# A change to a kernel

A Trainium2 kernel in Tile for eight cores. Each change is traced through the code before it is run; then its result is given, and at the end why.

## The inputs

From the reference program:

~~~python
D_MODEL = 1024
BATCH = 1
SEQ = 1024
DEPTH = 1
POOL_WIDTH = 512
POOL_WINDOWS = (2, 4, 8, 16)
N_POOL_GROUPS = len(POOL_WINDOWS)
POOL_GROUP = POOL_WIDTH // N_POOL_GROUPS
N_Q_HEADS = 8
N_KV_HEADS = 2
HEAD_DIM = 64
Q_GROUP = N_Q_HEADS // N_KV_HEADS
Q_WIDTH = N_Q_HEADS * HEAD_DIM
KV_WIDTH = N_KV_HEADS * HEAD_DIM
WINDOW = 128
BLOCK = 128
N_BRANCHES = 2
IN_WIDTH = POOL_WIDTH + Q_WIDTH + 2 * KV_WIDTH + N_BRANCHES * D_MODEL
D_FF = ((8 * D_MODEL + 3 * 256 - 1) // (3 * 256)) * 256
EPS = 1e-6
kernel_name = "hybrid_pool_swa_gated_encoder"
_drawn_inputs = setup_float32
def setup_float32(seed: int = 0) -> dict:
    key = jax.random.key(0)
    ks = jax.random.split(key, 16)
    f32 = jnp.float32
    def dense(k, shape, fan_in):
        return jax.random.normal(k, shape, f32) * (fan_in ** -0.5)
    def gain(k, shape):
        return 1.0 + 0.05 * jax.random.normal(k, shape, f32)
    return {
        "x": jax.random.normal(ks[0], (BATCH, SEQ, D_MODEL), f32),
        "norm_mix": gain(ks[1], (DEPTH, D_MODEL)),
        "w_in": dense(ks[2], (DEPTH, D_MODEL, IN_WIDTH), D_MODEL),
        "w_pool_group": dense(ks[3], (DEPTH, N_POOL_GROUPS, POOL_GROUP, POOL_GROUP), POOL_GROUP),
        "pool_scale": gain(ks[4], (DEPTH, POOL_WIDTH)),
        "sink": 0.5 * jax.random.normal(ks[5], (DEPTH, N_Q_HEADS), f32),
        "w_pool_branch": dense(ks[6], (DEPTH, POOL_WIDTH, D_MODEL), POOL_WIDTH),
        "w_attn_branch": dense(ks[7], (DEPTH, Q_WIDTH, D_MODEL), Q_WIDTH),
        "w_out": dense(ks[8], (DEPTH, D_MODEL, D_MODEL), D_MODEL),
        "norm_ffn": gain(ks[9], (DEPTH, D_MODEL)),
        "w_ffn_gate": dense(ks[10], (DEPTH, D_MODEL, D_FF), D_MODEL),
        "w_ffn_up": dense(ks[11], (DEPTH, D_MODEL, D_FF), D_MODEL),
        "w_ffn_down": dense(ks[12], (DEPTH, D_FF, D_MODEL), D_FF),
        "norm_final": gain(ks[13], (D_MODEL,)),
    }
def setup_float32(seed=0):
    import zlib
    import numpy as np
    out = dict(_drawn_inputs(seed))
    spreads = {}
    factors = {'sink': 8.0}
    for name, (base, spread) in spreads.items():
        noise = np.random.default_rng([zlib.crc32(name.encode()), seed]).standard_normal(out[name].shape)
        drawn = base * np.exp(spread * noise) if base else spread * noise
        out[name] = __import__('jax').numpy.asarray(drawn.astype(out[name].dtype))
    for name, factor in factors.items():
        out[name] = (out[name] * factor).astype(out[name].dtype)
    return out
def setup_inputs():
    return {k: jnp.asarray(v).astype(jnp.bfloat16) for k, v in setup_float32(0).items()}
~~~

## The kernel

This version passes the check below. Parts that the changes do not touch are left out, as marked.

~~~python
import numpy as np
import ml_dtypes
import concourse.bass as bass
import concourse.tile as tile
from concourse import mybir
from concourse.libnrt import (
    PhysicalAddress,
    get_dma_mask_from_physical,
    logical_to_physical_core_id,
)
from concourse.kernels.custom_comms.operand import DstId, remote_transfer
from concourse.masks import make_identity
BF = mybir.dt.bfloat16
F32 = mybir.dt.float32
ACT = mybir.ActivationFunctionType
ALU = mybir.AluOpType
NODE = 128
EPS = 1e-6
NEG = -1.0e30
def input_shard_spec():
    h = "hbm"
    return {
        "w_pool_group": (None, h, None, None),
        "pool_scale": (None, h),
        "sink": (None, h),
        "w_pool_branch": (None, None, h),
        "w_attn_branch": (None, None, h),
# ... lines 28 to 34 stand in the diff
    a = np.arange(128)[:, None]
    c = np.arange(384)[None, :]
    ad = np.abs(a - c + 128)
    for r in range(8):
        for i in range(2):
            kpos = (r // 2 * 2 + i - 1) * 128 + c
            ok = (ad <= 128) & (kpos >= 0) & (kpos < 1024)
            out[r, :, i, :] = np.where(ok, -ad * 2.0 ** (-4 * (r % 2)), NEG)
    return out.astype(ml_dtypes.bfloat16)
def pool_tables():
    win = (2, 4, 8, 16)
    main = np.zeros((8, 128, 2, 2, 256), np.float32)
    halo = np.zeros((8, 32, 2, 256), np.float32)
    for r in range(8):
        pair, par = r // 2, r % 2
        for g in range(2):
            w = win[2 * par + g]
            for tl in range(256):
                t = 256 * pair + tl
                lo, hi = max(t - w // 2, 0), min(t + w // 2, 1024)
                for s in range(lo, hi):
                    sl = s - 256 * pair
                    v = 1.0 / (hi - lo) - (1.0 if s == t else 0.0)
                    if 0 <= sl < 256:
                        main[r, sl % 128, sl // 128, g, tl] = v
                    elif sl < 0:
                        halo[r, sl + 16, g, tl] = v
# ... lines 62 to 67 stand in the diff
def kernel(tc, ins, outs):
    nc = tc.nc
    out = outs[0]
    x = ins["x"][0].rearrange("(b p) d -> b p d", p=128)
    w_in = ins["w_in"][0].rearrange("(ko p) n -> p ko n", p=128)
    from contextlib import ExitStack
    with ExitStack() as es:
        sb = es.enter_context(tc.sbuf_pool(name="sb", bufs=1))
        work = es.enter_context(tc.sbuf_pool(name="work", bufs=2))
        junk = es.enter_context(tc.sbuf_pool(name="junk", bufs=1))
        pp = es.enter_context(tc.tile_pool(name="pp", bufs=8, space=bass.MemoryType.PSUM))
        es.enter_context(tc.manual_schedule())
        mixes = ExitStack()
        scp = mixes.enter_context(tc.sbuf_pool(name="scp", bufs=8))
        mx = mixes.enter_context(tc.sbuf_pool(name="mx", bufs=1))
        def ps(shape, dt=F32):
            return pp.tile(shape, dt, tag="ps", name="ps")
        kv_r = sb.tile([128, 2, 192], BF, name="kv_r")
        zh = sb.tile([32, 256], BF, name="zh")
# ... lines 87 to 98 stand in the diff
        wq = mx.tile([128, 8, 256], BF, name="wq")
        wkv = mx.tile([128, 8, 128], BF, name="wkv")
        for arm in tc.SwitchCoreId([mybir.EngineType.SP], n=NODE):
            r = arm.logical % 8
            b0 = r // 2 * 2
            q0 = 512 + r % 2 * 256
            k0 = 1024 + r % 2 * 64
            nc.sync.dma_start(xs[0][:], x[b0])
            nc.sync.dma_start(grow[:], ins["norm_mix"][0].rearrange("(ko p) -> ko p", p=128))
            nc.sync.dma_start(xs[1][:], x[b0 + 1])
            for k in (slice(0, 4), slice(4, 8)):
# ... lines 110 to 112 left out
        nc.sync.dma_start(grow2[0:8, :], ins["norm_ffn"][0].rearrange("(ko p) -> ko p", p=128))
        nc.sync.dma_start(grow2[8:10, :], ins["pool_scale"][0].rearrange("(g p) -> g p", p=128))
        pid = nc.sync.partition_id()
        par = pid % 2
        H = (slice(0, 512), slice(512, 1024))
        queue = []
        loads = []
        def after(ins_, name):
            tc.add_manual_dep(
# ... lines 122 to 124 left out
                reason="short load queue",
            )
        def load(dst, src, cap=4):
            d = nc.sync.dma_start(dst, src)
            if cap and len(queue) >= cap:
                after(d.ins, queue[-cap])
            queue.append(d.ins.name)
            return d.ins
        def load_k(dst, src, n, step, cap=4):
            for k in range(0, n, step):
                e = min(n, k + step)
                loads.append(load(dst[:, k:e, :], src[:, k:e, :], cap))
        ms = sb.tile([128, 2, 2], F32, name="ms")
        gain1 = sb.tile([128, 8], F32, name="gain1")
        cols = sb.tile([128, 10], F32, name="cols")
        gain2, pscale = cols[:, 0:8], cols[:, 8:10]
# ... lines 141 to 148 stand in the diff
            sem = cc.sems[slot]
            for arm in tc.SwitchCoreId([mybir.EngineType.Pool], n=NODE):
                pa = PhysicalAddress.from_phys(arm.pa.phys ^ 1)
                cc.remote_dma_fused(
                    [
                        remote_transfer(
                            dst_ids=[DstId(rid=pa.rid, pnc=pa.pnc)],
                            dma_engine_mask=0xFFFF,
                            remote_sem=sem.sem,
                            src=src,
# ... lines 159 to 168 stand in the diff
                r = arm.logical % 8
                ends = []
                for step, (src, dst) in ((6, left), (2, right)):
                    there = _phys(arm, (r + step) % 8)
                    ends.append((there, get_dma_mask_from_physical(_phys(arm, r), there), src, dst))
                few = min(range(2), key=lambda e: bin(ends[e][1]).count("1"))
                masks = [m & ~ends[few][1] if e != few else m for e, (_, m, _, _) in enumerate(ends)]
                assert all(bin(m).count("1") == 8 for m in masks)
                cc.remote_dma_fused(
                    [
                        remote_transfer(
                            dst_ids=[DstId(rid=pa.rid, pnc=pa.pnc)],
                            dma_engine_mask=m,
                            remote_sem=cc.sems[slot].sem,
                            src=src,
                            dst=dst,
                        )
# ... lines 186 to 194 stand in the diff
        ident = sb.tile([128, 128], BF, name="ident")
        make_identity(nc, ident[:])
        neg_half = sb.tile([128, 1], F32, name="neg_half")
        nc.vector.memset(neg_half[:], -0.5)
        qsc = sb.tile([128, 2], F32, name="qsc")
        for a in range(2):
            for m in range(2):
                nc.vector.memset(qsc[a * 64 : a * 64 + 64, m : m + 1], 0.125 * 2.0 ** (2 * m + a + 1))
        nc.vector.memset(ms[:, :, 0:1], EPS)
# ... lines 204 to 207 left out
        pw_ = ps([128, 512])
        for _ in range(5):
            nc.tensor.matmul(pw_[:], warm[:, 0:128], warm[:], start=True, stop=True)
        d_tab = nc.inline_tensor(dist_table(), name="d_tab")
        mm_np, mh_np = pool_tables()
        mm_tab = nc.inline_tensor(mm_np, name="mm_tab")
        mh_tab = nc.inline_tensor(mh_np, name="mh_tab")
        sinkb = sb.tile([128, 4], BF, name="sinkb")
        load(sinkb[:], ins["sink"][0:1, :].to_broadcast([128, 4]), 0)
        wz = mx.tile([128, 8, 256], BF, name="wz")
        load_k(wz, w_in[:, :, bass.ds(par * 256, 256)], 8, 4, 0)
        d_sb = mx.tile([128, 2, 384], BF, name="d_sb")
        load(d_sb[:], d_tab[bass.ds(pid, 1)].rearrange("o p i k -> p (o i) k"), 0)
        mh_sb = mx.tile([32, 2, 256], BF, name="mh_sb")
# ... lines 222 to 228 stand in the diff
        mm_sb = mx.tile([128, 2, 2, 256], BF, name="mm_sb")
        load(mm_sb[:], mm_tab[bass.ds(pid, 1)].rearrange("o p s g t -> p (o s) g t"))
        load_k(wg[1], w_in[:, :, bass.ds(par * 512 + 2304, 512)], 8, 2)
        wbr = [sb.tile([128, 4, 512], BF, name=f"wbr{b}") for b in range(2)]
        for b, n in enumerate(("w_pool_branch", "w_attn_branch")):
            src = ins[n][0].rearrange("(h ko p) n -> h p ko n", p=128, ko=2)
            load(wbr[b][:, 0:2, :], src[bass.ds(par, 1)].rearrange("o p k n -> p (o k) n"))
            load(wbr[b][:, 2:4, :], src[bass.ds(1 - par, 1)].rearrange("o p k n -> p (o k) n"))
        wo = sb.tile([128, 4, 1024], BF, name="wo")
        load_k(wo, ins["w_out"][0].rearrange("(ko p) n -> p ko n", p=128), 4, 1)
        wgate = sb.tile([128, 8, 1408], BF, name="wgate")
        wup = sb.tile([128, 8, 1408], BF, name="wup")
        sg = ins["w_ffn_gate"][0].rearrange("(ko p) n -> p ko n", p=128)
        su = ins["w_ffn_up"][0].rearrange("(ko p) n -> p ko n", p=128)
        fgrp = [(0, 4), (4, 8), (8, 11)]
        held = None
        for f0, f1 in fgrp:
            s = slice(f0 * 128, f1 * 128)
# ... lines 247 to 256 stand in the diff
                src = ins["norm_final"][n * w : (n + 1) * w]
                load(g[n * R : (n + 1) * R, :], src.unsqueeze(0).to_broadcast([R, w]))
            gfl.append(g)
            same = (np.arange(128)[:, None] % R == np.arange(128)[None, :] % R).astype(np.float32)
            p = sb.tile([128, 128], F32, name=f"pairm{c}")
            load(p[:], nc.inline_tensor(same, name=f"pair_tab{c}")[:, :])
            pairm.append(p)
        gfl.append(gfl[1])
        pairm.append(pairm[1])
        uT = [mx.tile([128, 8, 128], BF, name=f"uT{i}") for i in range(2)]
        rstd = sb.tile([128, 2], F32, name="rstd")
        def stat_dve(src, acc, n=512, eps=EPS):
            sq = junk.tile([128, 512], BF, tag="sq", name="sq")
            nc.vector.tensor_tensor_reduce(sq[:, 0:n], src, src, 1.0 / 1024, eps, ALU.mult, ALU.add, acc)
        def stat_act(src, acc, n=512):
            sq = junk.tile([128, 1024], BF, tag="sqa", name="sqa")
            nc.scalar.activation(sq[:, 0:n], src, ACT.Square, scale=1.0 / 32, accum_out=acc)
        def rsq(dst, a, b):
            nc.gpsimd.tensor_tensor(a, a, b, ALU.add)
            nc.gpsimd.tensor_tensor(dst, a, neg_half[:, 0:1], ALU.pow)
        def xT(xn):
            pts = [ps([128, 4, 128], BF), ps([128, 4, 128], BF)]
            for k in range(8):
                nc.tensor.transpose(pts[k // 4][:, k % 4, :], xn[:, k * 128 : (k + 1) * 128], ident[:])
            return pts
        def evac_dve(dst, pts, gain, n=0):
            nc.vector.tensor_tensor(
                dst[:, 4 * n : 4 * n + 4, :],
                pts[n][:],
                gain[:, 4 * n : 4 * n + 4].unsqueeze(2).to_broadcast([128, 4, 128]),
                ALU.mult,
            )
        def evac_act(dst, pts, gain):
            for k in range(4):
                nc.scalar.activation(dst[:, 4 + k, :], pts[1][:, k, :], ACT.Copy, scale=gain[:, 4 + k : 5 + k])
        def norm1_e(j, pt):
            evac_dve(uT[j], pt, gain1)
            evac_act(uT[j], pt, gain1)
        def stats1(j):
            sq = junk.tile([128, 1024], BF, tag="sqa", name="sqa")
            nc.scalar.activation(sq[:], xs[j][:], ACT.Square, scale=1.0 / 32, accum_out=ms[:, j, 1:2])
            rsq(rstd[:, j : j + 1], ms[:, j, 0:1], ms[:, j, 1:2])
        qT = mx.tile([128, 2, 256], BF, name="qT")
        qn = [mx.tile([128, 256], BF, name=f"qn{i}") for i in range(2)]
        kT = mx.tile([128, 512], BF, name="kT")
        kv = [mx.tile([128, 192], BF, name=f"kv{i}") for i in range(2)]
        kvs = [kv_r[:, 0, :], kv[0][:], kv[1][:], kv_r[:, 1, :]]
        def q_mm(i):
            pq = ps([128, 256])
            for k in range(8):
                nc.tensor.matmul(pq[:], uT[i][:, k, :], wq[:, k, :], start=k == 0, stop=k == 7)
            nc.scalar.activation(qn[i][:], pq[:], ACT.Copy, scale=rstd[:, i : i + 1])
        def q_T(i):
            pt = ps([128, 2, 128], BF)
            for m in range(2):
                nc.tensor.transpose(pt[:, m, :], qn[i][:, m * 128 : (m + 1) * 128], ident[:])
            nc.vector.tensor_tensor(
                qT[:, :, i * 128 : (i + 1) * 128],
                pt[:],
                qsc[:].unsqueeze(2).to_broadcast([128, 2, 128]),
                ALU.mult,
            )
        def kv_mm(i):
            pk = ps([128, 128])
# ... lines 321 to 323 left out
            nc.scalar.activation(
                kv[i][:, 0:128].rearrange("p (a d) -> p a d", a=2),
                pk[:, 0:64].unsqueeze(1).to_broadcast([128, 2, 64]),
                ACT.Copy,
                scale=r,
            )
            return nc.vector.tensor_scalar(kv[i][:, 128:192], pk[:, 64:128], r, None, ALU.mult)
        def k_T(*js):
            pt = ps([128, len(js) * 128], BF)
            for n, j in enumerate(js):
                nc.tensor.transpose(pt[:, n * 128 : (n + 1) * 128], kvs[j][:, 0:128], ident[:])
            nc.vector.tensor_copy(kT[:, js[0] * 128 : (js[-1] + 1) * 128], pt[:])
        diag = mx.tile([128, 2, 128], F32, tag="dT", name="diag")
        rb = mx.tile([128, 2, 128], F32, name="rb")
        un = [mx.tile([128, 8, 128], BF, name=f"un{i}") for i in range(2)]
        def spread():
            pr = ps([128, 2, 128])
            nc.tensor.matmul(
                pr[:].rearrange("p i t -> p (i t)"), onesf[:], diag[:].rearrange("p i t -> p (i t)"), start=True, stop=True
            )
            nc.vector.tensor_copy(rb[:], pr[:])
        def unorm(i):
            nc.gpsimd.tensor_tensor(
                un[i][:], uT[i][:], rb[:, i, :].unsqueeze(1).to_broadcast([128, 8, 128]), ALU.mult
            )
        pgr = ps([128, 8], BF)
# ... lines 350 to 352 left out
        stats1(1)
        for i in range(2):
            nc.gpsimd.tensor_scalar(diag[:, i, :], identf[:], rstd[:, i : i + 1], None, ALU.mult)
        t0 = xT(xs[0])
        evac_dve(uT[0], t0, gain1, 0)
        evac_dve(uT[0], t0, gain1, 1)
        t1 = xT(xs[1])
        norm1_e(1, t1)
        q_mm(0)
# ... lines 362 to 368 stand in the diff
        k_T(1, 2)
        unorm(0)
        sink = sb.tile([128, 4], F32, name="sink")
        nc.gpsimd.tensor_copy(sink[:], sinkb[:])
        scs = {}
        rmax = [sb.tile([128, 4], F32, name=f"rmax{i}") for i in range(2)]
        def scores(i):
            for h in range(4):
                a, hh = h % 2, h // 2
                pt = ps([128, 384])
                nc.tensor.matmul(
                    pt[:],
# ... lines 381 to 387 left out
                nc.vector.tensor_tensor_reduce(
                    sc[:], pt[:], d_sb[:, i, :], 2.0 ** -(h + 1), -3.0e38, ALU.add, ALU.max, rmax[i][:, h : h + 1]
                )
        probs = [mx.tile([128, 4, 384], BF, name=f"p{i}") for i in range(2)]
# ... lines 392 to 395 left out
        def soft_a(i):
            nc.vector.tensor_tensor(nm[i][:], rmax[i][:], sink[:], ALU.max)
            nc.vector.tensor_tensor(es_[i][:], sink[:], nm[i][:], ALU.subtract)
            nc.vector.tensor_scalar(nm[i][:], nm[i][:], -1.0, None, ALU.mult)
            nc.scalar.activation(es_[i][:], es_[i][:], ACT.Exp)
            for h in range(4):
                nc.scalar.activation(
                    probs[i][:, h, :], scs[i, h][:], ACT.Exp, bias=nm[i][:, h : h + 1], accum_out=sums[i][:, h : h + 1]
                )
        def soft_b(i):
            nc.vector.tensor_tensor(sums[i][:], sums[i][:], es_[i][:], ALU.add)
            nc.vector.reciprocal(rden[i][:], sums[i][:])
            for h in range(4):
                nc.vector.tensor_scalar(probs[i][:, h, :], probs[i][:, h, :], rden[i][:, h : h + 1], None, ALU.mult)
        z = mx.tile([128, 2, 256], BF, name="z")
        def z_mm(b, mid=None):
            pz = ps([128, 256])
            for k in range(8):
                if mid and k == 4:
                    mid()
                nc.tensor.matmul(pz[:], uT[b][:, k, :], wz[:, k, :], start=k == 0, stop=k == 7)
            nc.scalar.activation(z[:, b, :], pz[:], ACT.Copy, scale=rstd[:, b : b + 1])
        z_mm(0)
        z_mm(1)
# ... lines 420 to 426 stand in the diff
        nc.vector.tensor_copy(cols[:], pgr[:])
        soft_a(0)
        scores(1)
        soft_a(1)
        th = {}
        def gates(b, i):
            gates_th(b, i, gates_mm(b, i))
        def gates_mm(b, i, ms=range(4), pg=None):
            pg = pg or ps([128, 4, 128])
# ... lines 436 to 445 left out
        def gates_th(b, i, pg):
            t = mx.tile([128, 4, 128], BF, name=f"th{b}{i}")
            nc.scalar.activation(t[:], pg[:], ACT.Tanh, scale=0.5)
            th[b, i] = t
        attn_o = [sb.tile([128, 2, 128], BF, name=f"attn_o{i}") for i in range(2)]
        pTs = [mx.tile([128, 3, 2, 2, 128], BF, name=f"pT{i}") for i in range(2)]
        def p_T(i):
            for hh in range(2):
                pt = ps([128, 3, 2, 128], BF)
                for a in range(2):
                    for kb in range(3):
                        nc.tensor.transpose(
                            pt[:, kb, a, :], probs[i][:, hh * 2 + a, kb * 128 : (kb + 1) * 128], ident[:]
                        )
                nc.vector.tensor_copy(pTs[i][:, :, :, hh, :], pt[:])
        def p_V(i):
            po = ps([128, 2, 128])
# ... lines 463 to 472 left out
            swap(1 + i, attn_r[i][:], attn_o[i][:])
        mg = {}
        def branch(b, i):
            pb = ps([128, 4, 128])
            if b == 0:
                rhs = [pool_o[:, k, i * 128 : (i + 1) * 128] for k in range(2)]
                rhs += [pool_r[:, k, i * 128 : (i + 1) * 128] for k in range(2)]
            else:
                rhs = [attn_o[i][:, k, :] for k in range(2)] + [attn_r[i][:, k, :] for k in range(2)]
# ... lines 482 to 493 left out
        def gated(b, i, ks=slice(0, 4)):
            if (b, i) not in ms_:
                ms_[b, i] = mx.tile([128, 4, 128], BF, name=f"mg{b}{i}")
            nc.vector.scalar_tensor_tensor(
                ms_[b, i][:, ks, :], th[b, i][:, ks, :], 1.0, mg[b, i][:, ks, :], ALU.add, ALU.mult
            )
        def merge(b, i):
            mT[i] = mx.tile([128, 4, 128], BF, name=f"mT{i}")
            for ks in (slice(0, 2), slice(2, 4)):
                gated(b, i, ks)
                nc.vector.tensor_tensor(mT[i][:, ks, :], ms_[0, i][:, ks, :], ms_[1, i][:, ks, :], ALU.add)
        hs = [sb.tile([128, 1024], F32, name=f"h{i}") for i in range(2)]
        ob = [sb.tile([128, 1024], BF, name=f"ob{i}") for i in range(2)]
        def w_out(i, ns=(0, 1)):
            for n in ns:
                pw = ps([128, 512])
                for k in range(4):
                    nc.tensor.matmul(pw[:], mT[i][:, k, :], wo[:, k, H[n]], start=k == 0, stop=k == 3)
                ev = nc.scalar.activation(ob[i][:, H[n]], pw[:], ACT.Copy, scale=0.5)
                nc.vector.scalar_tensor_tensor(
                    hs[i][:, H[n]], pw[:], 0.5, xs[i][:, H[n]], ALU.mult, ALU.add
                )
                if i == 0 and n == 1:
                    after(held, ev.ins.name)
                swap(3 + 2 * i + n, o_r[2 * i + n][:], ob[i][:, H[n]])
        ms2 = sb.tile([128, 2, 2], F32, name="ms2")
        rstd2 = sb.tile([128, 2], F32, name="rstd2")
        u2 = [sb.tile([128, 8, 128], BF, name=f"u2{i}") for i in range(2)]
        def sum_stats(hc, rcv, mst, dst, mid=None):
            nc.vector.tensor_tensor(hc[:, H[0]], hc[:, H[0]], rcv[0][:], ALU.add)
            stat_act(hc[:, H[0]], mst[:, 0:1])
            nc.gpsimd.tensor_scalar(mst[:, 0:1], mst[:, 0:1], EPS, None, ALU.add)
            nc.vector.tensor_tensor(hc[:, H[1]], hc[:, H[1]], rcv[1][:], ALU.add)
            if mid:
                mid()
            stat_dve(hc[:, H[1]], mst[:, 1:2], eps=mst[:, 0:1])
            nc.gpsimd.tensor_tensor(dst, mst[:, 1:2], neg_half[:, 0:1], ALU.pow)
        def norm2_a(i):
            sum_stats(hs[i], o_r[2 * i : 2 * i + 2], ms2[:, i, :], rstd2[:, i : i + 1])
        def norm2_x(i):
            xn = work.tile([128, 1024], BF, tag="xn", name="xn")
            r = rstd2[:, i : i + 1]
            nc.vector.tensor_scalar(xn[:, H[0]], hs[i][:, H[0]], r, None, ALU.mult)
# ... lines 537 to 543 stand in the diff
        dT = mx.tile([128, 2, 256], BF, tag="dT", name="dT")
        pd = ps([128, 2, 256])
        for g in range(2):
            gs = slice(g * 128, (g + 1) * 128)
            for b in range(2):
                nc.tensor.matmul(pd[:, g, :], z[:, b, gs], mm_sb[:, b, g, :], start=b == 0, stop=False)
            nc.tensor.matmul(pd[:, g, :], zh[:, gs], mh_sb[:, g, :], start=False, stop=True)
        nc.vector.tensor_copy(dT[:], pd[:])
# ... lines 552 to 554 left out
        py = ps([128, 2, 256])
        for g in range(2):
            nc.tensor.matmul(py[:, g, :], wgrp[:, g, :], dT[:, g, :], start=True, stop=True)
        for g in range(2):
            nc.scalar.activation(pool_o[:, g, :], py[:, g, :], ACT.Copy, scale=pscale[:, g : g + 1])
        swap(0, pool_r[:], pool_o[:])
# ... lines 561 to 574 left out
        norm2_a(0)
        gated(0, 1)
        pg11 = gates_mm(1, 1)
        branch(1, 1)
        gates_th(1, 1, pg11)
        x2 = norm2_x(0)
        merge(1, 1)
        norm2_b(0, x2)
# ... lines 583 to 593 stand in the diff
            f0, f1 = fgrp[g]
            nf = f1 - f0
            pgt = ps([128, nf, 128])
            pup = ps([128, nf, 128])
            for w, pt in ((wgate, pgt), (wup, pup)):
                for f in range(f0, f1):
                    for k in range(8):
                        nc.tensor.matmul(
                            pt[:, f - f0, :],
                            w[:, k, f * 128 : (f + 1) * 128],
                            u2[i][:, k, :],
                            start=k == 0,
                            stop=k == 7,
                        )
            return pgt, pup
        def gate_up_t(nf, pgt):
            t = work.tile([128, nf, 128], BF, tag="t", name="t")
            nc.scalar.activation(t[:], pgt[:], ACT.Tanh, scale=0.5)
            return t
        def gate_up_e(i, g, pgt, pup, t=None):
            f0, f1 = fgrp[g]
            nf = f1 - f0
            if t is None:
# ... lines 617 to 787 stand in the diff
~~~

## The check

Each version is built for the chip and then run in the instruction-level simulator with its race detector on. The run must end, and the outputs must be finite and agree with the reference within bounds. A version can fail by a data race, a semaphore race, a deadlock, NaN or inf, wrong values, a read of memory that it has not written, or a refusal by the build. The simulator fills memory that was never written with NaN and refuses most reads of bytes that still belong to an earlier tile. Tile gives a tile its slot at its first write; tiles of one tag take their slots in the order in which the code first writes them, while other ready work may be reordered; a deadlock over slots is found when the kernel is built.

## Change 1, to the kernel above

~~~diff
--- before.py
+++ after.py
@@ -28,7 +28,6 @@
         "w_out": (None, h, None),
         "w_ffn_gate": (None, None, h),
         "w_ffn_up": (None, None, h),
-        "w_ffn_down": (None, h, None),
     }
 def dist_table():
     out = np.zeros((8, 128, 2, 384), np.float32)
@@ -62,6 +61,12 @@
                     else:
                         halo[r, sl - 256 + 16, g, tl] = v
     return main.astype(ml_dtypes.bfloat16), halo.astype(ml_dtypes.bfloat16)
+def order_table():
+    out = np.zeros((2, 128, 128), np.float32)
+    a = np.arange(128)
+    for par in range(2):
+        out[par, (a + 64 * par) % 128, a] = 1.0
+    return out.astype(ml_dtypes.bfloat16)
 def _phys(arm, rank):
     chip = arm.logical - arm.logical % 8
     return logical_to_physical_core_id(chip + rank, arm.node_id_4 & 1, trn_type="TRN2")
@@ -87,12 +92,9 @@
         pool_r = sb.tile([128, 2, 256], BF, name="pool_r")
         attn_r = [sb.tile([128, 2, 128], BF, name=f"attn_r{i}") for i in range(2)]
         o_r = [sb.tile([128, 512], BF, name=f"o_r{i}") for i in range(4)]
-        f_r = [sb.tile([128, 512], BF, name=f"f_r{i}") for i in range(2)]
-        fl_r = [sb.tile([128, 512], BF, name="fl_r0")]
-        fl_r += [sb.tile([128, 256], BF, name=f"fl_r{i}") for i in (1, 2)]
-        gat = sb.tile([128, 3, 1024], BF, name="gat")
-        chunks = [(0, 64, 2), (64, 32, 4), (96, 32, 4)]
-        gatl = [nc.dram_tensor(f"gatl{c}", (3, R, 1024), BF, kind="Internal") for c, (_, R, P) in enumerate(chunks)]
+        act_r = [sb.tile([128, 11, 64], BF, name=f"act_r{i}") for i in range(2)]
+        chunks = [(0, 0, 64, 2), (1, 0, 32, 4), (1, 32, 32, 4)]
+        gatl = [nc.dram_tensor(f"gatl{c}", (8, R, 1024), BF, kind="Internal") for c, (_, _, R, _) in enumerate(chunks)]
         xs = [sb.tile([128, 1024], BF, name=f"xs{i}") for i in range(2)]
         grow = sb.tile([8, 128], BF, name="grow")
         grow2 = sb.tile([10, 128], BF, name="grow2")
@@ -141,8 +143,8 @@
         cc = es.enter_context(
             tc.collective(
                 replica_groups=[list(range(8))],
-                shared_outs=[t[:] for t in (kv_r, zh, pool_r, *attn_r, *o_r, *f_r, *fl_r, gat)] + [t[:, :, :] for t in gatl],
-                sems=12 + 4 + 2 + 2,
+                shared_outs=[t[:] for t in (kv_r, zh, pool_r, *attn_r, *o_r, *act_r)] + [t[:, :, :] for t in gatl],
+                sems=9 + 3 + 2 + 2,
             )
         )
         def swap(slot, dst, src, expected=2500):
@@ -159,10 +161,9 @@
                             dst=dst,
                         )
                     ],
-                    local_sem=cc.sems[16],
+                    local_sem=cc.sems[12],
                 )
-                if slot != 11:
-                    cc.wait_inc(cc.sems[16], 16, acquire_for_writing=[src])
+                cc.wait_inc(cc.sems[12], 16, acquire_for_writing=[src])
             cc.wait_inc(sem, 16, acquire=[dst], expected_ns=expected)
         def to_neighbors(slot, left, right, whole, expected=2500):
             for arm in tc.SwitchCoreId([mybir.EngineType.Pool], n=2 * NODE):
@@ -186,9 +187,9 @@
                         for m, (there, _, src, dst) in zip(masks, ends)
                         for pa in [PhysicalAddress.from_phys(there)]
                     ],
-                    local_sem=cc.sems[16],
+                    local_sem=cc.sems[12],
                 )
-                cc.wait_inc(cc.sems[16], 16, acquire_for_writing=[left[0], right[0]])
+                cc.wait_inc(cc.sems[12], 16, acquire_for_writing=[left[0], right[0]])
             cc.wait_inc(cc.sems[slot], 16, acquire=[whole], expected_ns=expected)
         warm = sb.tile([128, 512], BF, tag="gfl0", name="warm")
         nc.vector.memset(warm[:], 0.0)
@@ -222,7 +223,6 @@
         load(mh_sb[:], mh_tab[bass.ds(pid, 1)].rearrange("o p g t -> p (o g) t"), 0)
         wgrp = sb.tile([128, 2, 128], BF, name="wgrp")
         load(wgrp[:], ins["w_pool_group"][0].rearrange("g c d -> c g d"), 0)
-        gfin = sb.tile([128, 1024], BF, name="gfin")
         wg = [mx.tile([128, 8, 512], BF, name=f"wg{b}") for b in range(2)]
         load_k(wg[0], w_in[:, :, bass.ds(par * 512 + 1280, 512)], 8, 2, 0)
         held0 = loads[-4]
@@ -247,10 +247,12 @@
             load_k(wgate[:, :, s], sg[:, :, s], 8, 2)
             load_k(wup[:, :, s], su[:, :, s], 8, 2)
             held = held or (f0 and loads[-9])
-        load(gfin[:], ins["norm_final"][:].unsqueeze(0).to_broadcast([128, 1024]))
+        order = sb.tile([128, 128], BF, name="order")
+        order_tab = nc.inline_tensor(order_table(), name="order_tab")
+        load(order[:], order_tab[bass.ds(par, 1)].rearrange("o p n -> p (o n)"))
         gfl = []
         pairm = []
-        for c, (_, R, P) in enumerate(chunks[:2]):
+        for c, (_, _, R, P) in enumerate(chunks[:2]):
             w = 1024 // P
             g = sb.tile([128, w], BF, tag=f"gfl{c}", name=f"gfl{c}")
             for n in range(P):
@@ -362,7 +364,7 @@
         q_mm(1)
         after(held0, kv_mm(0).ins.name)
         kv_mm(1)
-        to_neighbors(18, (kv[0][:], kv_r[:, 1, :]), (kv[1][:], kv_r[:, 0, :]), kv_r[:])
+        to_neighbors(14, (kv[0][:], kv_r[:, 1, :]), (kv[1][:], kv_r[:, 0, :]), kv_r[:])
         spread()
         q_T(0)
         q_T(1)
@@ -420,7 +422,7 @@
         k_T(0)
         k_T(3)
         scores(0)
-        to_neighbors(19, (z[0:16, 0, :], zh[16:32, :]), (z[112:128, 1, :], zh[0:16, :]), zh[:])
+        to_neighbors(15, (z[0:16, 0, :], zh[16:32, :]), (z[112:128, 1, :], zh[0:16, :]), zh[:])
         unorm(1)
         pgr = ps([128, 10], BF)
         nc.tensor.transpose(pgr[:], grow2[:], ident[0:10, 0:10])
@@ -537,7 +539,11 @@
             nc.scalar.activation(xn[:, H[1]], hs[i][:, H[1]], ACT.Copy, scale=r)
             return xn
         def norm2_b(i, xn):
-            pt = xT(xn)
+            pt = [ps([128, 4, 128]), ps([128, 4, 128])]
+            for k in range(8):
+                nc.tensor.matmul(
+                    pt[k // 4][:, k % 4, :], xn[:, k * 128 : (k + 1) * 128], order[:], start=True, stop=True
+                )
             evac_dve(u2[i], pt, gain2)
             evac_act(u2[i], pt, gain2)
         pg00 = gates_mm(0, 0)
@@ -583,11 +589,12 @@
         w_out(1)
         mixes.close()
         fp = es.enter_context(tc.sbuf_pool(name="fp", bufs=1, reuse_waits="tile"))
-        wdn = fp.tile([128, 11, 1024], BF, name="wdn")
-        sd = ins["w_ffn_down"][0].rearrange("(ko p) n -> p ko n", p=128)
-        for f0, f1 in fgrp:
-            load_k(wdn[:, f0:f1, :], sd[:, f0:f1, :], f1 - f0, 1)
-        act = [fp.tile([128, 11, 128], BF, name=f"act{i}") for i in range(2)]
+        wdn = [fp.tile([128, 11, 1024], BF, name=f"wdn{h}") for h in range(2)]
+        sd = ins["w_ffn_down"][0].rearrange("(h ko p) n -> h p ko n", h=2, p=128)
+        for h in range(2):
+            src = sd[bass.ds(1 - par if h else par, 1)].rearrange("o p k n -> p (o k) n")
+            load_k(wdn[h], src, 11, 1)
+        act = [fp.tile([128, 2, 11, 64], BF, name=f"act{i}") for i in range(2)]
         def gate_up(i, g):
             gate_up_e(i, g, *gate_up_mm(i, g))
         def gate_up_mm(i, g):
@@ -617,171 +624,121 @@
                 t = gate_up_t(nf, pgt)
             sg_ = work.tile([128, nf, 128], BF, tag="sg", name="sg")
             nc.vector.scalar_tensor_tensor(sg_[:], t[:], 1.0, pgt[:], ALU.add, ALU.mult)
-            nc.vector.tensor_tensor(act[i][:, f0:f1, :], sg_[:], pup[:], ALU.mult)
-        ms3 = sb.tile([128, 2], F32, name="ms3")
-        rstd3 = sb.tile([128, 1], F32, name="rstd3")
-        fb = fp.tile([128, 1024], BF, name="fb")
-        y0 = fp.tile([128, 1024], BF, name="y0")
-        width = [1024 // P for _, _, P in chunks]
+            nc.vector.scalar_tensor_tensor(
+                act[i][:, :, f0:f1, :].rearrange("p h f r -> p f h r"),
+                sg_[:].rearrange("p f (h r) -> p f h r", h=2),
+                0.5,
+                pup[:].rearrange("p f (h r) -> p f h r", h=2),
+                ALU.mult,
+                ALU.mult,
+            )
+            if g == 2:
+                swap(7 + i, act_r[i][:], act[i][:, 1, :, :])
+        width = [1024 // P for *_, P in chunks]
         hl = [fp.tile([128, w], F32, name=f"hl{c}") for c, w in enumerate(width)]
-        hg = fp.tile([128, 512], F32, name="hg")
-        fbl = [fp.tile([128, w], BF, name=f"fbl{c}") for c, w in enumerate(width)]
         yl = [fp.tile([128, w], BF, name=f"yl{c}") for c, w in enumerate(width)]
-        msl = [sb.tile([128, 2], F32, name=f"msl{c}") for c in range(3)]
+        msl = [sb.tile([128, 1], F32, name=f"msl{c}") for c in range(3)]
         stdl = [sb.tile([128, 1], F32, name=f"stdl{c}") for c in range(3)]
         rstdl = [sb.tile([128, 1], F32, name=f"rstdl{c}") for c in range(3)]
-        def down0():
-            for n in range(2):
-                pw = ps([128, 512])
-                for k in range(11):
-                    nc.tensor.matmul(pw[:], act[0][:, k, :], wdn[:, k, H[n]], start=k == 0, stop=k == 10)
-                nc.scalar.activation(fb[:, H[n]], pw[:], ACT.Copy, scale=0.5)
-                nc.vector.scalar_tensor_tensor(hs[0][:, H[n]], pw[:], 0.5, hs[0][:, H[n]], ALU.mult, ALU.add)
-                swap(7 + n, f_r[n][:], fb[:, H[n]])
-        def final0_a(mid):
-            sum_stats(hs[0], f_r, ms3, rstd3[:], mid)
-        def final0_b():
-            nc.vector.scalar_tensor_tensor(y0[:, H[0]], hs[0][:, H[0]], rstd3[:], gfin[:, H[0]], ALU.mult, ALU.mult)
-            nc.vector.scalar_tensor_tensor(y0[:, H[1]], hs[0][:, H[1]], rstd3[:], gfin[:, H[1]], ALU.mult, ALU.mult)
-        def halves():
-            for c, (r0, R, P) in enumerate(chunks):
-                w = width[c]
-                for n in range(P):
-                    nc.sync.dma_start(hl[c][n * R : (n + 1) * R, :], hs[1][r0 : r0 + R, n * w : (n + 1) * w])
-        def down1(c):
-            r0, R, P = chunks[c]
+        def residual():
+            for arm in tc.SwitchCoreId([mybir.EngineType.SP], n=NODE):
+                mine = arm.logical % 2 * 64
+                for c, (b, r0, R, P) in enumerate(chunks):
+                    w = width[c]
+                    r = mine + r0
+                    for n in range(P):
+                        nc.sync.dma_start(hl[c][n * R : (n + 1) * R, :], hs[b][r : r + R, n * w : (n + 1) * w])
+        def down(c, h, pw):
+            b, r0, R, P = chunks[c]
             w = width[c]
-            pw = ps([128, 512])
+            a = act_r[b][:] if h else act[b][:, 0, :, :]
             for k in range(11):
                 for n in range(P):
                     nc.tensor.matmul(
                         pw[n * R : (n + 1) * R, 0:w],
-                        act[1][:, k, r0 : r0 + R],
-                        wdn[:, k, n * w : (n + 1) * w],
-                        start=k == 0,
-                        stop=k == 10,
+                        a[:, k, r0 : r0 + R],
+                        wdn[h][:, k, n * w : (n + 1) * w],
+                        start=h == 0 and k == 0,
+                        stop=h == 1 and k == 10,
                         tile_position=(0, n * R),
                     )
-            nc.scalar.activation(fbl[c][:], pw[:, 0:w], ACT.Copy, scale=0.5)
-            swap(9 + c, fl_r[c][:], fbl[c][:])
-            return pw
-        def res1(c, pw):
+        def stats(c, pw):
             w = width[c]
-            nc.vector.scalar_tensor_tensor(hl[c][:], pw[:, 0:w], 0.5, hl[c][:], ALU.mult, ALU.add)
-        Q = (slice(0, 256), slice(256, 512))
-        def add1(c, q=0):
-            nc.vector.tensor_tensor(hl[c][:, Q[q]], hl[c][:, Q[q]], fl_r[c][:, Q[q]], ALU.add)
-        def rstd1_a(c):
+            nc.vector.tensor_tensor(hl[c][:], pw[:, 0:w], hl[c][:], ALU.add)
+            stat_dve(hl[c][:], msl[c][:], w, EPS / chunks[c][3])
+        def row_stats(c):
             pr = ps([128, 1])
-            nc.tensor.matmul(pr[:], pairm[c][:], msl[c][:, 0:1], start=True, stop=c > 0)
-            if c == 0:
-                nc.tensor.matmul(pr[:], pairm[c][:], msl[c][:, 1:2], start=False, stop=True)
+            nc.tensor.matmul(pr[:], pairm[c][:], msl[c][:], start=True, stop=True)
             nc.scalar.activation(stdl[c][:], pr[:], ACT.Sqrt)
-        def rstd1_b(c):
+        def final(c):
             nc.vector.reciprocal(rstdl[c][:], stdl[c][:])
-        def out1(c):
-            nc.vector.scalar_tensor_tensor(
-                yl[c][:, Q[0]], hl[c][:, Q[0]], rstdl[c][:], gfl[c][:, Q[0]], ALU.mult, ALU.mult
-            )
+            nc.vector.scalar_tensor_tensor(yl[c][:], hl[c][:], rstdl[c][:], gfl[c][:], ALU.mult, ALU.mult)
         def gmask(arm, r):
             return get_dma_mask_from_physical(_phys(arm, r), _phys(arm, 0))
-        def send(src, dst, slot, last=False):
-            w = src.shape[1] // 2
+        def send(c):
+            _, _, R, P = chunks[c]
+            w = width[c]
             for arm in tc.SwitchCoreId([mybir.EngineType.Pool], n=2 * NODE):
                 r = arm.logical % 8
-                if r < 2:
+                if r == 0:
                     continue
                 pa = PhysicalAddress.from_phys(_phys(arm, 0))
-                half = slice(r % 2 * w, r % 2 * w + w)
-                mask = gmask(arm, r)
-                if slot == 12:
-                    ends = [(mask, src[:, half], dst[:, r // 2 - 1, half])]
-                else:
-                    _, R, P = chunks[slot - 13]
-                    cw = 1024 // P
-                    h0, h1 = r % 2 * R // 2, (r % 2 + 1) * R // 2
-                    bits = [1 << i for i in range(16) if mask >> i & 1]
-                    ends = [
-                        (
-                            sum(bits[n::P]),
-                            src[n * R + h0 : n * R + h1, :],
-                            dst[r // 2 - 1, h0:h1, n * cw : (n + 1) * cw],
-                        )
-                        for n in range(P)
-                    ]
+                bits = [1 << i for i in range(16) if gmask(arm, r) >> i & 1]
                 cc.remote_dma_fused(
                     [
                         remote_transfer(
                             dst_ids=[DstId(rid=pa.rid, pnc=pa.pnc)],
-                            dma_engine_mask=m,
-                            remote_sem=cc.sems[slot].sem,
-                            src=a,
-                            dst=b,
+                            dma_engine_mask=sum(bits[n::P]),
+                            remote_sem=cc.sems[9 + c].sem,
+                            src=yl[c][n * R : (n + 1) * R, :],
+                            dst=gatl[c][r, :, n * w : (n + 1) * w],
                         )
-                        for m, a, b in ends
+                        for n in range(P)
                     ],
-                    local_sem=cc.sems[17],
+                    local_sem=cc.sems[13],
                 )
-                if last:
-                    n = 4 * bin(gmask(arm, r)).count("1")
-                    srcs = [t[:] for t in (y0, *yl)]
-                    cc.wait_inc(cc.sems[17], n, acquire_for_writing=srcs, block_collective=True)
+                if c == 2:
+                    srcs = [t[:] for t in yl]
+                    cc.wait_inc(cc.sems[13], 3 * len(bits), acquire_for_writing=srcs, block_collective=True)
         p0 = gate_up_mm(0, 0)
         norm2_a(1)
         gate_up_e(0, 0, *p0)
         x2 = norm2_x(1)
         gate_up(0, 1)
         norm2_b(1, x2)
-        halves()
+        residual()
         gate_up(0, 2)
         gate_up(1, 0)
         gate_up(1, 1)
-        down0()
-        p12 = gate_up_mm(1, 2)
-        t12 = gate_up_t(3, p12[0])
+        gate_up(1, 2)
         nc.scalar.activation(stdl[0][:], neg_half[:], ACT.Sqrt, scale=-1.0)
-        final0_a(lambda: gate_up_e(1, 2, *p12, t12))
-        final0_b()
-        send(y0[:], gat, 12)
-        d = [down1(c) for c in range(2)]
-        res1(0, d[0])
-        res1(1, d[1])
-        add1(0, 0)
-        stat_act(hl[0][:, Q[0]], msl[0][:, 0:1], 256)
-        nc.gpsimd.tensor_tensor(hg[:, Q[0]], hl[0][:, Q[0]], gfl[0][:, Q[0]], ALU.mult)
-        d.append(down1(2))
-        add1(0, 1)
-        nc.gpsimd.tensor_tensor(hg[:, Q[1]], hl[0][:, Q[1]], gfl[0][:, Q[1]], ALU.mult)
-        stat_dve(hl[0][:, Q[1]], msl[0][:, 1:2], 256, EPS / 2)
-        rstd1_a(0)
-        res1(2, d[2])
-        add1(1)
-        rstd1_b(0)
-        stat_dve(hl[1][:], msl[1][:, 0:1], 256, EPS / 4)
-        nc.scalar.activation(yl[0][:], hg[:], ACT.Copy, scale=rstdl[0][:])
-        send(yl[0][:], gatl[0], 13)
-        rstd1_a(1)
-        add1(2)
-        stat_dve(hl[2][:], msl[2][:, 0:1], 256, EPS / 4)
-        rstd1_a(2)
-        rstd1_b(1)
-        out1(1)
-        send(yl[1][:], gatl[1], 14)
-        rstd1_b(2)
-        out1(2)
-        send(yl[2][:], gatl[2], 15, last=True)
-        cc.wait_inc(cc.sems[16], 16, acquire_for_writing=[fbl[2][:]], block_collective=True)
-        orows = out[0].rearrange("(p r) d -> r p d", p=4)
+        d = [ps([128, 512]) for _ in chunks]
+        down(0, 0, d[0])
+        down(0, 1, d[0])
+        stats(0, d[0])
+        down(1, 0, d[1])
+        row_stats(0)
+        final(0)
+        send(0)
+        down(1, 1, d[1])
+        stats(1, d[1])
+        down(2, 0, d[2])
+        row_stats(1)
+        final(1)
+        send(1)
+        down(2, 1, d[2])
+        stats(2, d[2])
+        row_stats(2)
+        final(2)
+        send(2)
+        rows = out[0].rearrange("(p b h r) d -> b p h r d", b=2, h=2, r=64)
         for arm in tc.SwitchCoreId([mybir.EngineType.Pool, mybir.EngineType.SP], n=2 * NODE):
             if arm.logical % 8 != 0:
                 continue
-            cnt = sum(bin(gmask(arm, r)).count("1") for r in range(2, 8))
-            nc.sync.dma_start(orows[0:128, 0, :], y0[:])
-            cc.wait_inc(cc.sems[12], cnt, acquire=[gat[:]], expected_ns=1500)
-            nc.sync.dma_start(orows[0:128, 1:4, :], gat[:])
-            rows = [orows[128 + r0 : 128 + r0 + R] for r0, R, _ in chunks]
-            own = lambda c: nc.gpsimd.dma_start(rows[c][:, 0, :].rearrange("r (n k) -> n r k", n=chunks[c][2]), yl[c][:])
-            for c in range(3):
-                own(c)
-                cc.wait_inc(cc.sems[13 + c], cnt, acquire=[gatl[c][:, :, :]], expected_ns=1500)
-                nc.sync.dma_start(rows[c][:, 1:4, :].rearrange("r p d -> p r d"), gatl[c][:, :, :])
+            cnt = sum(bin(gmask(arm, r)).count("1") for r in range(1, 8))
+            for c, (b, r0, R, P) in enumerate(chunks):
+                dst = rows[b][:, :, r0 : r0 + R, :]
+                nc.sync.dma_start(dst[0, 0].rearrange("r (n k) -> n r k", n=P), yl[c][:])
+                cc.wait_inc(cc.sems[9 + c], cnt, acquire=[gatl[c][:, :, :]], expected_ns=1500)
+                nc.sync.dma_start(dst[0, 1], gatl[c][1])
+                nc.sync.dma_start(dst[1:4], gatl[c][2:8].rearrange("(p h) r d -> p h r d", h=2))
~~~

### Trace

1. The hunks, in order.
- `input_shard_spec` loses `w_ffn_down`, so that input arrives whole, with 2816 rows. `order_table` is new.
- `f_r`, `fl_r` and `gat` go; `act_r` (two [128,11,64] BF) comes. `chunks` becomes (block, r0, R, P), and `gatl` is (8,R,1024).
- Semaphores go from 20 to 9+3+2+2 = 16. The local semaphore becomes 12, the send semaphore 13, the neighbours 14 and 15. The `slot != 11` exception goes.
- `gfin` goes and `order` is loaded. `gfl` and `pairm` unpack four fields.
- `norm2_b` uses matmuls against `order` into F32 PSUM.
- `wdn` becomes two [128,11,1024] tiles and `act` becomes [128,2,11,64].
- `gate_up_e` writes a permuted output with a factor 0.5, then calls `swap(7 + i, ...)`.
- The tail is new: `residual`, `down`, `stats`, `row_stats`, `final`, `send` and the output arms.

2. The row permutation. Does `order` put the core's own rows first? The table sets `out[par, (a + 64 * par) % 128, a] = 1.0`, and the matmul gives out[d,a] = sum over t of xn[t,d]·order[t,a] = xn[(a+64·par)%128, d]. For par 0, a=0 gives row 0 and a=64 gives row 64. For par 1, a=0 gives row 64 and a=127 gives row 63. Columns 0..63 are therefore the core's own rows and 64..127 the partner's, in the partner's own order.

3. PSUM in `norm2_b`. [128,4,128] F32 is 2048 bytes, one bank. Four single matmuls with `start=True` share that bank; the Trainium skill's PSUM page says a first matmul clears bits, not data. Nothing accumulates afterwards, so the earlier columns survive. Both operands are BF and the output is F32 in PSUM. The evacuations read on VectorE and ScalarE, one PSUM operand each.

4. Is `order` written in time, or is there a cycle? Its load follows the gate and up loads on SP. One of these, `held`, waits by `after(held, ev.ins.name)` for the evacuation of `w_out(0)`. `norm2_b(0)` comes after `w_out(0)` and that evacuation needs nothing from `order`. The chain is w_out(0), held, order, norm2_b(0): late, but no cycle.

5. `gate_up_e`. The output for g=0 is `act[i][:, :, 0:4, :]` viewed as p f h r, with steps f 64, h 704, r 1. `sg_` is BF in SBUF with shape [4,2,64]; `pup` is F32 in PSUM with the same shape, and it is the only PSUM tensor. The groups write f 0..3, 4..7 and 8..10, so all 11 are filled before the swap.
   Is the operand too deep for `scalar_tensor_tensor`? The inputs fold to fewer dimensions, but the output keeps three free ones, since 704 is not 128. The Trainium skill's scalar-operand page describes a three-by-3-D tensor-tensor layout that holds no immediates; for the layout with an immediate the Trainium skill does not say how many dimensions fit. This stays an open risk of a refusal.

6. The factor 0.5. tanh(0.5g)+1, times g, times 0.5·up equals silu(g)·up. The old code applied 0.5 after the down projection; `stats` now adds `pw` unscaled. The factor appears once.

7. The exchange. `swap(7 + i, act_r[i][:], act[i][:, 1, :, :])` sends [128,11,64] to [128,11,64]. Slots 0, 1–2, 3–6 and 7–8 are distinct and stay below 9. The feature half received belongs to parity 1-par, and `wdn[1]` loads `1 - par`. With h=2 and p=128, 2816 rows give ko=11. The rows match by step 2.
   The wait on semaphore 12 now follows every swap, so the deleted final wait for `fbl[2]` has nothing left to cover. No increment on 12 is left unconsumed.

8. `down`. Chunk 0 has P=2, R=64, w=512: outputs at partitions 0 and 64. Chunks 1 and 2 have P=4, R=32, w=256: partitions 0, 32, 64, 96. Each n has its own quadrants. Its first matmul has h=0, k=0 and start true; the last has h=1, k=10 and stop true; the middle ones accumulate. Can one n's start clear another's bits? The PSUM page limits clearing to the quadrants written, and these are disjoint. `stats` is called after both h passes.
   PSUM slots: first writes go d0, d1, pr0, d2, pr1, pr2, with eight slots. Each `pr` is released by its Sqrt, so no slot cycle forms.

9. Residual and statistics. `mine = arm.logical % 2 * 64`; for chunk 2, par 1, r = 96 and the slice is 96:128. All chunks stay within 128 rows. `hs` is complete after `norm2_a(1)`, called before `residual()`, and is not written later. `hl` receives P slices covering all 128 partitions before `stats`.
   The seed EPS/P summed over P partitions by `pairm` gives EPS once. Chunk 2 uses `gfl[1]` and `pairm[1]`, which have the same R=32. The Sqrt and reciprocal give rstd.

10. Space. `sb` loses 2048+2048+6144+2048 = 12288 bytes in `f_r`, `fl_r`, `gat` and `gfin`, a little more with `ms3` and `rstd3`, and gains 2816+256. `fp` grows from 42496 to 45056+5632+4096+2048 = 56832 bytes. The named `mx` tiles and `scp` (8 × 1536) alone exceed that, and `fp` opens after `mixes.close()`. The peak therefore does not grow. Whether SP waits for the freed bytes on `wdn` and `hl` is left to `reuse_waits="tile"`; Tile generates these semaphores from the tile accesses.

11. The gather. For each r from 1 to 7, `bits[n::P]` partitions the mask among the P transfers, so one chunk adds the mask's population to semaphore 9+c. The waiting side sums the same populations over `range(1, 8)`, and each chunk has its own semaphore. Locally three sends total `3 * len(bits)`.
   Is r=1 counted on both sides? Yes: only `r == 0` is skipped. What the mask helper gives for a same-HBM pair is not printed, but sender and receiver use the same `gmask`.

12. The output. Token = 256p+128b+64h+r. `dst[0, 0]` takes the core's own `yl`, `dst[0, 1]` takes `gatl[c][1]`, and `dst[1:4]` takes [3,2,R,1024] from ranks 2..7 split as (p h). `gatl[c][0]` is never written and never read. Each `gatl` read follows its `acquire`. Rows 0..63 of block 0, and 0..31 and 32..63 of block 1, over eight ranks, cover all 1024 tokens.

13. Weighing. Row order, feature halves, scale, semaphore counts and the output map all close. The riskiest new access is the remote write of `act_r` read by `down(c, 1, ...)`; it closes with `cc.wait_inc(sem, 16, acquire=[dst], expected_ns=expected)`. The three-dimensional output of the `scalar_tensor_tensor` remains the main chance of a refusal, with no printed line against it. The forecast is a pass, with a build refusal second.

Verdict before the run: it passes the check (chance of passing: 64 in 100).

### Result

The version was refused by the build.

~~~text
AssertionError: scalar_tensor_tensor: out lowers to [[1408, 128], [64, 4], [704, 2], [1, 64]], which has 3 free dimensions of more than one element; the compiler back end takes at most two besides the partition dimension (contiguous dimensions merge: slice or rearrange the operand so that they do, or issue one scalar_tensor_tensor per outer index) (the compiler back end: "ScalarTensorTensor instruction requires 2D or 3D inputs")
~~~

## Why change 1 failed

Another version passed the same check. Against the failing version (the hunks that bear on the fault; 4 others are left out):

~~~diff
--- before.py
+++ after.py
@@ -600,21 +601,21 @@
         def gate_up_mm(i, g):
             f0, f1 = fgrp[g]
             nf = f1 - f0
-            pgt = ps([128, nf, 128])
-            pup = ps([128, nf, 128])
+            pgt = ps([128, 2, nf, 64])
+            pup = ps([128, 2, nf, 64])
             for w, pt in ((wgate, pgt), (wup, pup)):
                 for f in range(f0, f1):
                     for k in range(8):
                         nc.tensor.matmul(
-                            pt[:, f - f0, :],
+                            pt[:, :, f - f0, :],
                             w[:, k, f * 128 : (f + 1) * 128],
-                            u2[i][:, k, :],
+                            u2[i][:, k, :].rearrange("p (h r) -> p h r", h=2),
                             start=k == 0,
                             stop=k == 7,
                         )
             return pgt, pup
         def gate_up_t(nf, pgt):
-            t = work.tile([128, nf, 128], BF, tag="t", name="t")
+            t = work.tile([128, 2, nf, 64], BF, tag="t", name="t")
             nc.scalar.activation(t[:], pgt[:], ACT.Tanh, scale=0.5)
             return t
         def gate_up_e(i, g, pgt, pup, t=None):
@@ -622,13 +623,13 @@
             nf = f1 - f0
             if t is None:
                 t = gate_up_t(nf, pgt)
-            sg_ = work.tile([128, nf, 128], BF, tag="sg", name="sg")
+            sg_ = work.tile([128, 2, nf, 64], BF, tag="sg", name="sg")
             nc.vector.scalar_tensor_tensor(sg_[:], t[:], 1.0, pgt[:], ALU.add, ALU.mult)
             nc.vector.scalar_tensor_tensor(
-                act[i][:, :, f0:f1, :].rearrange("p h f r -> p f h r"),
-                sg_[:].rearrange("p f (h r) -> p f h r", h=2),
+                act[i][:, :, f0:f1, :],
+                sg_[:],
                 0.5,
-                pup[:].rearrange("p f (h r) -> p f h r", h=2),
+                pup[:],
                 ALU.mult,
                 ALU.mult,
             )
~~~

The refused instruction is the second `scalar_tensor_tensor` in `gate_up_e`. Its output is `act[i][:, :, f0:f1, :].rearrange("p h f r -> p f h r")`, with `act[i]` shaped [128, 2, 11, 64].

A partition row holds 2·11·64 = 1408 elements. Reordered to f, h, r, the steps are 64, 704 and 1. For g=0, nf is 4, so the pattern is [64, 4], [704, 2], [1, 64], exactly the message's list. Neighbours merge only if the outer step equals the inner step times its count: 704·2 is not 64, and 1·64 is not 704. Three free dimensions stay, and the message allows two. That limit comes from the message.

The passing version lays the PSUM and work tiles out as [128, 2, nf, 64], lets the matmul write `pt[:, :, f - f0, :]`, and gives the instruction `act[i][:, :, f0:f1, :]` unpermuted. There f and r merge (64 = 1·64), leaving [704, 2], [1, 256] for nf=4. The operands `sg_[:]` and `pup[:]` are contiguous. This cures the cause, since the operand itself changes.

The four hunks left out are not printed here; the message names only this operand.

On a chip. The build refuses this version, so no program exists and nothing reaches a chip.

The trace in hindsight. Step 5 went wrong. It found the right operand and the right count, "the output keeps three free ones, since 704 is not 128", but its reason is not the merge test, which compares 64 with 704·2 and 704 with 1·64. It then left the matter at "the Trainium skill does not say", and step 13 forecast a pass although this was its only open risk of a refusal.

The printed code held a hint. The old line, a `tensor_tensor`, wrote `act[i][:, f0:f1, :]`, whose free part merges into one run, and the other printed `scalar_tensor_tensor` calls also use slices that need at most two free dimensions. The new operand had no printed precedent on that instruction. The scalar-operand page ties the three 3-D pattern layout to having no immediates, while this call carries 0.5, which pointed towards a tighter layout.

Step 5's "the inputs fold to fewer dimensions" is right: h and r are adjacent in `sg_` and `pup`, so both fold.

Step 10's sum of the four large tiles that leave `sb` is right: its four terms are `f_r`, `fl_r`, `gat` and `gfin`.

To carry over. When a change adds a `rearrange` to an operand of `scalar_tensor_tensor`, write out its [step, count] pairs, merge those where the outer step equals inner step times count, and expect a build refusal if more than two free dimensions remain. An unprecedented pattern on an instruction with an immediate should not be left open under a forecast of a pass.
